# Placement of the layer-0 modulation chunks among the FFN hooks

A Trainium2 kernel in Tile, reviewed for correctness before it was run.

## The reference

~~~python
import math
import jax
import jax.numpy as jnp
from jax import lax
import numpy as np
D_MODEL = 1024
BATCH = 1
SEQ = 256
DEPTH = 2
GRID_W = 64
CTX_LEN = 256
D_FF = 2816
N_MOD = 9
NORM_EPS = 1e-6
NA_HEADS = 8
NA_HEAD_DIM = 32
NA_ROWS = 8
NA_COLS = 16
RET_HEADS = 4
RET_QK_DIM = 64
RET_V_DIM = 128
RET_CHUNK = 128
ROPE_BASE = 10000.0
S5_GROUPS = 16
S5_GROUP_CH = 16
S5_STATE = 64
NA_WIDTH = NA_HEADS * NA_HEAD_DIM
RET_QK_WIDTH = RET_HEADS * RET_QK_DIM
RET_V_WIDTH = RET_HEADS * RET_V_DIM
S5_WIDTH = S5_GROUPS * S5_GROUP_CH
MIX_WIDTH = NA_WIDTH + RET_V_WIDTH + S5_WIDTH
IN_SPLITS = (NA_WIDTH, NA_WIDTH, NA_WIDTH, RET_QK_WIDTH, RET_QK_WIDTH, RET_V_WIDTH, RET_V_WIDTH, S5_WIDTH)
IN_WIDTH = sum(IN_SPLITS)
kernel_name = "hybrid_natten_retnet_s5_macaron_block"
def rms_norm(x):
    xf = x.astype(jnp.float32)
    return (xf * lax.rsqrt(jnp.mean(xf * xf, axis=-1, keepdims=True) + NORM_EPS)).astype(x.dtype)
def modulate(h, shift, scale):
    return h * (1 + scale) + shift
def swiglu(h, w_in, w_out):
    a, b = jnp.split(h @ w_in, 2, axis=-1)
    return (jax.nn.silu(a) * b) @ w_out
def to_heads(z, n_heads):
    b, t, _ = z.shape
    return z.reshape(b, t, n_heads, -1).transpose(0, 2, 1, 3)
def from_heads(z):
    b, h, t, d = z.shape
    return z.transpose(0, 2, 1, 3).reshape(b, t, h * d)
def axial_rope(z):
    n, d = z.shape[-2], z.shape[-1]
    nf = d // 4
    inv = ROPE_BASE ** (-jnp.arange(nf, dtype=jnp.float32) / nf)
    t = jnp.arange(n)
    row = (t // GRID_W).astype(jnp.float32)
    col = (t % GRID_W).astype(jnp.float32)
    ang = jnp.concatenate([row[:, None] * inv, col[:, None] * inv], axis=-1)
    cos = jnp.cos(ang).astype(z.dtype)
    sin = jnp.sin(ang).astype(z.dtype)
    z1, z2 = jnp.split(z, 2, axis=-1)
    return jnp.concatenate([z1 * cos - z2 * sin, z1 * sin + z2 * cos], axis=-1)
def neighborhood_attention(q, k, v, kc, vc, rpb, rows):
    b, h, n, dh = q.shape
    kr = min(NA_ROWS, rows)
    qg = q.reshape(b, h, rows, GRID_W, dh)
    kg = k.reshape(b, h, rows, GRID_W, dh)
    vg = v.reshape(b, h, rows, GRID_W, dh)
    col_start = np.clip(np.arange(GRID_W) - NA_COLS // 2, 0, GRID_W - NA_COLS)
    col_idx = col_start[:, None] + np.arange(NA_COLS)[None, :]
    col_off = col_idx - np.arange(GRID_W)[:, None] + NA_COLS - 1
    scale = dh ** -0.5
    n_loc = kr * NA_COLS
    def one_row(r):
        rs = jnp.clip(r - kr // 2, 0, rows - kr)
        k_win = lax.dynamic_slice_in_dim(kg, rs, kr, axis=2)[:, :, :, col_idx]
        v_win = lax.dynamic_slice_in_dim(vg, rs, kr, axis=2)[:, :, :, col_idx]
        q_row = lax.dynamic_index_in_dim(qg, r, axis=2, keepdims=False)
        row_off = rs + jnp.arange(kr) - r + NA_ROWS - 1
        bias = jnp.transpose(rpb[:, row_off][:, :, col_off], (0, 2, 1, 3))
        s_loc = jnp.einsum('bhwd,bhiwjd->bhwij', q_row, k_win).astype(jnp.float32) * scale
        s_loc = s_loc + bias[None].astype(jnp.float32)
        s_ctx = jnp.einsum('bhwd,bhld->bhwl', q_row, kc).astype(jnp.float32) * scale
        s = jnp.concatenate([s_loc.reshape(b, h, GRID_W, n_loc), s_ctx], axis=-1)
        p = jax.nn.softmax(s, axis=-1).astype(v.dtype)
        p_loc = p[..., :n_loc].reshape(b, h, GRID_W, kr, NA_COLS)
        p_ctx = p[..., n_loc:]
        return (jnp.einsum('bhwij,bhiwjd->bhwd', p_loc, v_win)
                + jnp.einsum('bhwl,bhld->bhwd', p_ctx, vc))
    out = lax.map(one_row, jnp.arange(rows))
    return jnp.transpose(out, (1, 0, 3, 2, 4)).reshape(b, n, h * dh)
def context_attention(qc, kc, vc):
    scale = qc.shape[-1] ** -0.5
    s = jnp.einsum('bhqd,bhkd->bhqk', qc, kc).astype(jnp.float32) * scale
    p = jax.nn.softmax(s, axis=-1).astype(vc.dtype)
    return from_heads(jnp.einsum('bhqk,bhkd->bhqd', p, vc))
def retention_chunkwise(q, k, v, log_g, s0, inclusive):
    f32 = jnp.float32
    b, h, t, dk = q.shape
    dv = v.shape[-1]
    nc = t // RET_CHUNK
    qc = q.astype(f32).reshape(b, h, nc, RET_CHUNK, dk)
    kc = k.astype(f32).reshape(b, h, nc, RET_CHUNK, dk)
    vc = v.astype(f32).reshape(b, h, nc, RET_CHUNK, dv)
    pos = jnp.arange(RET_CHUNK, dtype=f32)
    diff = pos[:, None] - pos[None, :]
    mask = (diff >= 0) if inclusive else (diff > 0)
    lg = log_g[:, None, None]
    dmat = jnp.where(mask, jnp.exp(lg * jnp.where(mask, diff, 0.0)), 0.0)
    scores = jnp.einsum('bhnid,bhnjd->bhnij', qc, kc) * dmat[None, :, None]
    o_intra = jnp.einsum('bhnij,bhnjv->bhniv', scores, vc)
    w_end = jnp.exp(log_g[:, None] * (RET_CHUNK - 1 - pos))
    kv = jnp.einsum('bhnjd,hj,bhnjv->bhndv', kc, w_end, vc)
    g_chunk = jnp.exp(log_g * RET_CHUNK)[:, None, None]
    if s0 is None:
        s0 = jnp.zeros((b, h, dk, dv), f32)
    def step(s, kv_n):
        return g_chunk * s + kv_n, s
    s_last, s_prev = lax.scan(step, s0.astype(f32), jnp.moveaxis(kv, 2, 0))
    w_in = jnp.exp(log_g[:, None] * (pos + 1.0))
    o_cross = jnp.einsum('bhnid,nbhdv->bhniv', qc, s_prev) * w_in[None, :, None, :, None]
    return (o_intra + o_cross).reshape(b, h, t, dv), s_last
def retention_final_state(k, v, log_g):
    t = k.shape[2]
    w = jnp.exp(log_g[:, None] * (t - 1 - jnp.arange(t, dtype=jnp.float32)))
    return jnp.einsum('bhtd,ht,bhtv->bhdv', k.astype(jnp.float32), w, v.astype(jnp.float32))
def retention_output(o, gate, gn_gain):
    mu = jnp.mean(o, axis=-1, keepdims=True)
    var = jnp.mean(jnp.square(o - mu), axis=-1, keepdims=True)
    o = from_heads((o - mu) * lax.rsqrt(var + NORM_EPS)) * gn_gain.astype(jnp.float32)
    return (jax.nn.silu(gate.astype(jnp.float32)) * o).astype(gate.dtype)
def retention_mixer(q, k, v, gate, qc, kc, vc, gate_c, decay, gn_gain, need_ctx):
    log_g = jax.nn.log_sigmoid(decay.astype(jnp.float32))
    flip = lambda z: jnp.flip(z, axis=2)
    y_ctx = None
    if need_ctx:
        oc_f, s_f = retention_chunkwise(qc, kc, vc, log_g[0], None, True)
        oc_b, s_b = retention_chunkwise(flip(qc), flip(kc), flip(vc), log_g[1], None, False)
        y_ctx = retention_output(oc_f + flip(oc_b), gate_c, gn_gain)
    else:
        s_f = retention_final_state(kc, vc, log_g[0])
        s_b = retention_final_state(flip(kc), flip(vc), log_g[1])
    o_f, _ = retention_chunkwise(q, k, v, log_g[0], s_f, True)
    o_b, _ = retention_chunkwise(flip(q), flip(k), flip(v), log_g[1], s_b, False)
    y = retention_output(o_f + flip(o_b), gate, gn_gain)
    return y, y_ctx
def s5_discretize(a_re, a_im, log_dt, b_re, b_im):
    f32 = jnp.float32
    a_re = jnp.minimum(a_re.astype(f32), -1e-4)
    a_im = a_im.astype(f32)
    dt = jnp.exp(log_dt.astype(f32))[..., None]
    mag = jnp.exp(dt * a_re)
    ab_re = mag * jnp.cos(dt * a_im)
    ab_im = mag * jnp.sin(dt * a_im)
    den = a_re * a_re + a_im * a_im
    nr = ab_re - 1.0
    f_re = ((nr * a_re + ab_im * a_im) / den)[..., None]
    f_im = ((ab_im * a_re - nr * a_im) / den)[..., None]
    br = b_re.astype(f32)[None]
    bi = b_im.astype(f32)[None]
    bb_re = f_re * br - f_im * bi
    bb_im = f_re * bi + f_im * br
    return ab_re, ab_im, bb_re, bb_im
def _ssm_combine(e1, e2):
    ar1, ai1, br1, bi1 = e1
    ar2, ai2, br2, bi2 = e2
    return (ar1 * ar2 - ai1 * ai2,
            ar1 * ai2 + ai1 * ar2,
            ar2 * br1 - ai2 * bi1 + br2,
            ar2 * bi1 + ai2 * br1 + bi2)
def s5_scan(u, ab_re, ab_im, bb_re, bb_im, s0_re, s0_im):
    bu_re = jnp.einsum('tbgc,gpc->tbgp', u, bb_re)
    bu_im = jnp.einsum('tbgc,gpc->tbgp', u, bb_im)
    if s0_re is not None:
        bu_re = bu_re.at[0].add(ab_re * s0_re - ab_im * s0_im)
        bu_im = bu_im.at[0].add(ab_re * s0_im + ab_im * s0_re)
    shape = (u.shape[0], 1) + ab_re.shape
    a_re = jnp.broadcast_to(ab_re, shape)
    a_im = jnp.broadcast_to(ab_im, shape)
    _, _, x_re, x_im = lax.associative_scan(_ssm_combine, (a_re, a_im, bu_re, bu_im), axis=0)
    return x_re, x_im
def s5_readout(x_re, x_im, c_re, c_im):
    return (jnp.einsum('tbgp,gcp->tbgc', x_re, c_re.astype(jnp.float32))
            - jnp.einsum('tbgp,gcp->tbgc', x_im, c_im.astype(jnp.float32)))
def s5_glu(y, w_glu):
    a, g = jnp.split(jax.nn.gelu(y).astype(w_glu.dtype) @ w_glu, 2, axis=-1)
    return a * jax.nn.sigmoid(g)
def s5_mixer(u, uc, a_re, a_im, log_dt, b_re, b_im, c_re, c_im, d, w_glu, need_ctx):
    b, n, _ = u.shape
    l = uc.shape[1]
    ut = u.astype(jnp.float32).reshape(b, n, S5_GROUPS, S5_GROUP_CH).transpose(1, 0, 2, 3)
    uct = uc.astype(jnp.float32).reshape(b, l, S5_GROUPS, S5_GROUP_CH).transpose(1, 0, 2, 3)
    ab_re, ab_im, bb_re, bb_im = s5_discretize(a_re, a_im, log_dt, b_re, b_im)
    d_gc = d.astype(jnp.float32).reshape(S5_GROUPS, S5_GROUP_CH)
    y = ut * d_gc
    y_c = uct * d_gc if need_ctx else None
    for dn in range(2):
        fl = (lambda z: jnp.flip(z, axis=0)) if dn == 1 else (lambda z: z)
        xc_re, xc_im = s5_scan(fl(uct), ab_re[dn], ab_im[dn], bb_re[dn], bb_im[dn], None, None)
        x_re, x_im = s5_scan(fl(ut), ab_re[dn], ab_im[dn], bb_re[dn], bb_im[dn], xc_re[-1], xc_im[-1])
        y = y + fl(s5_readout(x_re, x_im, c_re[dn], c_im[dn]))
        if need_ctx:
            y_c = y_c + fl(s5_readout(xc_re, xc_im, c_re[dn], c_im[dn]))
    out = s5_glu(y.transpose(1, 0, 2, 3).reshape(b, n, S5_WIDTH), w_glu).astype(u.dtype)
    out_c = None
    if need_ctx:
        out_c = s5_glu(y_c.transpose(1, 0, 2, 3).reshape(b, l, S5_WIDTH), w_glu).astype(u.dtype)
    return out, out_c
def token_mixing(h, hc, w_in, na_q_gain, na_k_gain, na_rpb, ret_decay, ret_gn,
                 s5_a_re, s5_a_im, s5_log_dt, s5_b_re, s5_b_im, s5_c_re, s5_c_im, s5_d, s5_w_glu,
                 need_ctx):
    rows = h.shape[1] // GRID_W
    cuts = [int(v) for v in np.cumsum(IN_SPLITS)[:-1]]
    qa, ka, va, qb, kb, vb, gb, ub = jnp.split(h @ w_in, cuts, axis=-1)
    qa_c, ka_c, va_c, qb_c, kb_c, vb_c, gb_c, ub_c = jnp.split(hc @ w_in, cuts, axis=-1)
    qk_norm = lambda z, g: rms_norm(to_heads(z, NA_HEADS)) * g
    k_ac = qk_norm(ka_c, na_k_gain)
    v_ac = to_heads(va_c, NA_HEADS)
    y_a = neighborhood_attention(qk_norm(qa, na_q_gain), qk_norm(ka, na_k_gain),
                                 to_heads(va, NA_HEADS), k_ac, v_ac, na_rpb, rows)
    k_scale = RET_QK_DIM ** -0.5
    q_b = axial_rope(to_heads(qb, RET_HEADS))
    k_b = axial_rope(to_heads(kb, RET_HEADS)) * k_scale
    y_b, y_b_c = retention_mixer(q_b, k_b, to_heads(vb, RET_HEADS), gb,
                                 to_heads(qb_c, RET_HEADS), to_heads(kb_c, RET_HEADS) * k_scale,
                                 to_heads(vb_c, RET_HEADS), gb_c, ret_decay, ret_gn, need_ctx)
    y_c, y_c_c = s5_mixer(ub, ub_c, s5_a_re, s5_a_im, s5_log_dt, s5_b_re, s5_b_im,
                          s5_c_re, s5_c_im, s5_d, s5_w_glu, need_ctx)
    y = jnp.concatenate([y_a.astype(h.dtype), y_b.astype(h.dtype), y_c.astype(h.dtype)], axis=-1)
    y_ctx = None
    if need_ctx:
        y_a_c = context_attention(qk_norm(qa_c, na_q_gain), k_ac, v_ac)
        y_ctx = jnp.concatenate([y_a_c.astype(h.dtype), y_b_c.astype(h.dtype), y_c_c.astype(h.dtype)], axis=-1)
    return y, y_ctx
def setup_inputs(seed: int = 0) -> dict:
    key = jax.random.key(seed)
    ks = iter(jax.random.split(key, 32))
    f32 = jnp.float32
    D = D_MODEL
    def nrm(shape, s):
        return jax.random.normal(next(ks), shape, f32) * s
    x = nrm((BATCH, SEQ, D), 1.0)
    c = nrm((BATCH, D), 1.0)
    ctx = nrm((BATCH, CTX_LEN, D), 1.0)
    c_ctx = nrm((D,), 1.0)
    w_mod = nrm((DEPTH, D, N_MOD * D), 0.5 * D ** -0.5)
    b_mod = nrm((DEPTH, N_MOD * D), 0.02)
    ffn1_w_in = nrm((DEPTH, D, 2 * D_FF), D ** -0.5)
    ffn1_w_out = nrm((DEPTH, D_FF, D), D_FF ** -0.5)
    w_in = nrm((DEPTH, D, IN_WIDTH), D ** -0.5)
    w_out = nrm((DEPTH, MIX_WIDTH, D), MIX_WIDTH ** -0.5)
    na_q_gain = 1.0 + nrm((DEPTH, NA_HEAD_DIM), 0.05)
    na_k_gain = 1.0 + nrm((DEPTH, NA_HEAD_DIM), 0.05)
    na_rpb = nrm((DEPTH, NA_HEADS, 2 * NA_ROWS - 1, 2 * NA_COLS - 1), 0.2)
    ret_base = jnp.asarray(np.log(2.0 ** (5 + np.arange(RET_HEADS)) - 1.0), f32)
    ret_decay = ret_base + nrm((DEPTH, 2, RET_HEADS), 0.05)
    ret_gn = 1.0 + nrm((DEPTH, RET_V_WIDTH), 0.05)
    s5_a_re = -0.5 + nrm((DEPTH, 2, S5_GROUPS, S5_STATE), 0.01)
    s5_a_im = jnp.pi * jnp.arange(S5_STATE, dtype=f32) + nrm((DEPTH, 2, S5_GROUPS, S5_STATE), 0.01)
    s5_log_dt = jax.random.uniform(next(ks), (DEPTH, 2, S5_GROUPS), f32,
                                   minval=math.log(1e-3), maxval=math.log(1e-1))
    s5_b_re = nrm((DEPTH, S5_GROUPS, S5_STATE, S5_GROUP_CH), S5_GROUP_CH ** -0.5)
    s5_b_im = nrm((DEPTH, S5_GROUPS, S5_STATE, S5_GROUP_CH), S5_GROUP_CH ** -0.5)
    s5_c_re = nrm((DEPTH, 2, S5_GROUPS, S5_GROUP_CH, S5_STATE), S5_STATE ** -0.5)
    s5_c_im = nrm((DEPTH, 2, S5_GROUPS, S5_GROUP_CH, S5_STATE), S5_STATE ** -0.5)
    s5_d = nrm((DEPTH, S5_WIDTH), 0.5)
    s5_w_glu = nrm((DEPTH, S5_WIDTH, 2 * S5_WIDTH), S5_WIDTH ** -0.5)
    ffn2_w_in = nrm((DEPTH, D, 2 * D_FF), D ** -0.5)
    ffn2_w_out = nrm((DEPTH, D_FF, D), D_FF ** -0.5)
    return {"x": x, "c": c, "ctx": ctx, "c_ctx": c_ctx, "w_mod": w_mod, "b_mod": b_mod,
            "ffn1_w_in": ffn1_w_in, "ffn1_w_out": ffn1_w_out, "w_in": w_in, "w_out": w_out,
            "na_q_gain": na_q_gain, "na_k_gain": na_k_gain, "na_rpb": na_rpb,
            "ret_decay": ret_decay, "ret_gn": ret_gn,
            "s5_a_re": s5_a_re, "s5_a_im": s5_a_im, "s5_log_dt": s5_log_dt,
            "s5_b_re": s5_b_re, "s5_b_im": s5_b_im, "s5_c_re": s5_c_re, "s5_c_im": s5_c_im,
            "s5_d": s5_d, "s5_w_glu": s5_w_glu, "ffn2_w_in": ffn2_w_in, "ffn2_w_out": ffn2_w_out}
def reference(x, c, ctx, c_ctx, w_mod, b_mod, ffn1_w_in, ffn1_w_out, w_in, w_out,
              na_q_gain, na_k_gain, na_rpb, ret_decay, ret_gn,
              s5_a_re, s5_a_im, s5_log_dt, s5_b_re, s5_b_im, s5_c_re, s5_c_im, s5_d, s5_w_glu,
              ffn2_w_in, ffn2_w_out):
    xc = ctx
    sc = jax.nn.silu(c)[:, None, :]
    scc = jax.nn.silu(c_ctx)[None, None, :]
    for l in range(DEPTH):
        need_ctx = l < DEPTH - 1
        m = jnp.split(sc @ w_mod[l] + b_mod[l], N_MOD, axis=-1)
        mc = jnp.split(scc @ w_mod[l] + b_mod[l], N_MOD, axis=-1)
        x = x + 0.5 * m[2] * swiglu(modulate(rms_norm(x), m[0], m[1]), ffn1_w_in[l], ffn1_w_out[l])
        xc = xc + 0.5 * mc[2] * swiglu(modulate(rms_norm(xc), mc[0], mc[1]), ffn1_w_in[l], ffn1_w_out[l])
        y, y_ctx = token_mixing(modulate(rms_norm(x), m[3], m[4]), modulate(rms_norm(xc), mc[3], mc[4]),
                                w_in[l], na_q_gain[l], na_k_gain[l], na_rpb[l], ret_decay[l], ret_gn[l],
                                s5_a_re[l], s5_a_im[l], s5_log_dt[l], s5_b_re[l], s5_b_im[l],
                                s5_c_re[l], s5_c_im[l], s5_d[l], s5_w_glu[l], need_ctx)
        x = x + m[5] * (y @ w_out[l])
        x = x + 0.5 * m[8] * swiglu(modulate(rms_norm(x), m[6], m[7]), ffn2_w_in[l], ffn2_w_out[l])
        if need_ctx:
            xc = xc + mc[5] * (y_ctx @ w_out[l])
            xc = xc + 0.5 * mc[8] * swiglu(modulate(rms_norm(xc), mc[6], mc[7]), ffn2_w_in[l], ffn2_w_out[l])
    return x
_drawn_inputs = setup_inputs
def setup_inputs(seed=0):
    import zlib
    import numpy as np
    out = dict(_drawn_inputs(seed))
    spreads = {}
    factors = {'na_q_gain': 8.0,
     'na_k_gain': 8.0,
     'na_rpb': 25.56,
     'ret_gn': 5.791,
     's5_a_re': 64.0,
     's5_a_im': 30.824,
     's5_log_dt': 34.688,
     's5_b_re': 43.856,
     's5_b_im': 42.88,
     's5_c_re': 45.616,
     's5_c_im': 43.648}
    for name, (base, spread) in spreads.items():
        noise = np.random.default_rng([zlib.crc32(name.encode()), seed]).standard_normal(out[name].shape)
        drawn = base * np.exp(spread * noise) if base else spread * noise
        out[name] = jnp.asarray(drawn.astype(out[name].dtype))
    for name, factor in factors.items():
        out[name] = (out[name] * factor).astype(out[name].dtype)
    return out
~~~

## The kernel before

This version passed the check below.

Parts that the change does not touch are left out, as marked.

~~~python
import heapq
import math
import numpy as np
import concourse.bass as bass
import concourse.tile as tile
from concourse import mybir
F32 = mybir.dt.float32
F32R = mybir.dt.float32r
I32 = mybir.dt.int32
AF = mybir.ActivationFunctionType
ALU = mybir.AluOpType
AX = mybir.AxisListType
D = 1024
SEQ = 256
CTX = 256
T = SEQ + CTX
L = 2
DFF = 2816
NF = DFF // 128
ND = D // 128
HEAD = (1, 1, 1, 1, 2, 2)
PARTS = ((0, 6), (6, 12), (12, 18), (18, 22))
SPLIT = 6
EPS = 1e-6
GRID_W = 64
STREAMS = ((1, slice(0, 256)), (0, slice(256, 512)))
REST_PARTS = (("lgx", 24), ("wpos", 16), ("gn", 8), ("g2", 4), ("sel4", 4), ("swap", 128), ("rope", 512), ("s5raw", 96),
              ("s5d", 4), ("id32", 32))
REST = sum(n for _, n in REST_PARTS)
PERM = np.concatenate([np.arange(s, 256, 4) for s in range(4)])
# ... lines 31 to 146 left out
class Sched:
    WINDOW, BOOST = 2500, 0
# ... lines 149 to 232 left out
    LAG = dict(PEPE=0, PEACT=267, PEDVE=196, PEPOOL=230, ACTPE=261, ACTACT=100, ACTDVE=131, ACTPOOL=218, DVEPE=257, DVEACT=130,
               DVEDVE=100, DVEPOOL=155, POOLPE=203, POOLACT=75, POOLDVE=65, POOLPOOL=100)
# ... lines 235 to 285 left out
        byprio = sorted(range(len(ops)), key=lambda i: (ops[i].base, i))
        for r, i in enumerate(byprio):
            ops[i].rank = r
        safe = self.profile([ops[i] for i in byprio])
        for o in ops:
            o.nd = len(o.deps)
            o.ready = 0.0
            for d in o.deps:
                ops[d].users.append(o.i)
        free = {k: v[0] for k, v in self.pools.items() if v[0]}
        engs = ("PE", "ACT", "DVE", "POOL", "SP")
        clock = dict.fromkeys(engs, 0.0)
        avail = {e: [] for e in engs}
        for o in ops:
            if o.nd == 0:
                heapq.heappush(avail[o.key], (o.prio, o.i))
        done = [False] * len(ops)
        oldest = front = 0
        pe = [i for i in byprio if ops[i].key == "PE"]
        table = [None]
        order = []
        releases = []
        slots = {k: [(0.0, i) for i in range(n)] for k, n in free.items()}
        dma = dge = 0.0
        now = 0.0
        port = 0.0
        strips, mode, held = set(), None, []
        left = len(ops)
        while left:
            while releases and releases[0][0] <= now:
                at, k, slot = heapq.heappop(releases)
                free[k] += 1
                heapq.heappush(slots[k], (at, slot))
            while oldest < len(byprio) and done[byprio[oldest]]:
                oldest += 1
            first = ops[byprio[min(oldest, len(byprio) - 1)]].base
            while front < len(pe) and done[pe[front]]:
                front += 1
            reach = ops[pe[min(front, len(pe) - 1)]].base
            nxt = None
            moved = False
            for e in engs:
                if clock[e] > now:
                    nxt = clock[e] if nxt is None else min(nxt, clock[e])
                    continue
                skipped, pick = [], None
                if e == "PE" and held:
                    pick = held.pop(0)
                while avail[e] and pick is None:
                    p, i = heapq.heappop(avail[e])
                    o = ops[i]
                    if done[i] or p != o.prio:
                        continue
                    if o.base > first + self.WINDOW or o.base > reach + o.near:
                        skipped.append((p, i))
                        if len(skipped) > 400:
                            break
                        continue
                    if o.ready > now:
                        skipped.append((p, i))
                        nxt = o.ready if nxt is None else min(nxt, o.ready)
                        if len(skipped) > 400:
                            break
                        continue
                    need = {}
                    for t in o.tiles:
                        if t.real is None and t.pool in free:
                            for q in t.pools:
                                need[q] = need.get(q, 0) + 1
                    if any(free[k] < c or not self.fits(safe[k], oldest, o.rank, c, k) for k, c in need.items()):
                        skipped.append((p, i))
                        if len(skipped) > 400:
                            break
                        continue
                    pick = o
                    break
                for s in skipped:
                    heapq.heappush(avail[e], s)
                if pick is None:
                    continue
                o = pick
                moved = True
                for t in o.tiles:
                    if t.real is None:
                        t.real = True
                        if t.pool == "bank":
                            for i in t.ops:
                                x = ops[i]
                                if not done[i]:
                                    x.prio -= self.BOOST
                                    if x.nd == 0 and x is not o:
                                        heapq.heappush(avail[x.key], (x.prio, i))
                        if t.pool in free:
                            for q in t.pools:
                                free[q] -= 1
                                t.slot[q] = heapq.heappop(slots[q])[1]
                                safe[q][:t.first] += 1
                c = o.cost
                wait = 0.0
                if o.port:
                    wait = max(0.0, port - now)
                    port = now + wait + max(20.0, c - 60)
                    c += wait
                if e == "PE":
                    held += o.group or []
                    if o.mode != mode:
                        c += 140.0
                        mode = o.mode
                    if o.strip is None or o.strip in strips:
                        strips = set()
                    elif strips:
                        c = 14.0
                    if o.strip is not None:
                        strips.add(o.strip)
                if o.table and o.table != table[0]:
                    c += 1283
                    table[0] = o.table
                o.start = now
                if o.method.startswith("dma"):
                    dge = max(now + c, dge) + (640 if o.tiles[-1].pool != "raw" and len(o.tiles) > 1 else 465)
                    dma = max(dge + 650, dma) + (o.lat - 2100.0)
                    end = dma + 1400.0
                    clock[e] = now + c
                    fin = end
                else:
                    clock[e] = now + c
                    fin = now + c + o.lat
                o.end = fin
                nxt = clock[e] if nxt is None else min(nxt, clock[e])
                done[o.i] = True
                left -= 1
                order.append(o)
                for u in o.users:
                    x = ops[u]
                    x.nd -= 1
                    lag = fin if e == "SP" else now + c + self.LAG.get(e + x.key, 150)
                    x.ready = max(x.ready, lag)
                    if x.nd == 0:
                        heapq.heappush(avail[x.key], (x.prio, x.i))
                for t in o.tiles:
                    t.left -= 1
                    if t.left == 0 and t.pool in free:
                        for q in t.pools:
                            heapq.heappush(releases, (fin, q, t.slot[q]))
                            safe[q][:t.last + 1] -= 1
            if moved:
                continue
            if releases:
                nxt = releases[0][0] if nxt is None else min(nxt, releases[0][0])
            if nxt is None or nxt <= now:
                raise RuntimeError("no instruction can start")
            now = nxt
        self.makespan = max(clock.values())
        self.busy = {e: sum(o.cost for o in ops if o.key == e) for e in engs}
        return order
    def profile(self, ops):
        out = {k: np.zeros(len(ops) + 1, np.int32) for k, v in self.pools.items() if v[0]}
        last, begun = {}, set()
        for r, o in enumerate(ops):
            for t in o.tiles:
                last[t] = r
        for r, o in enumerate(ops):
            for t in o.tiles:
                if t not in begun and t.pool in out:
                    begun.add(t)
                    t.first, t.last = r, last[t]
                    for q in t.pools:
                        out[q][r:last[t] + 1] += 1
        for k, v in out.items():
            i = int(v.argmax())
            assert v[i] <= self.pools[k][0], (k, v[i], ops[i].i, [t.name for t in last if t.pool == k and t.first <= i <= last[t]])
        return out
    def fits(self, held, oldest, rank, n, k):
        return rank <= oldest or held[oldest:rank].max() + n <= self.pools[k][0]
    def issue(self, order):
        for t in {t for o in order for t in o.tiles}:
            t.real = None
        idle = 0.0
        for o in order:
            for t in o.tiles:
                if t.real is None:
                    t.real = self.pools[t.pool][1](t.shape, t.dtype, t.name, t.slot.get(t.pool))
                    if t.pool == "bank" and o.key == "PE":
                        self.fill(t.real, o.start - idle, o.start)
            if o.key == "PE":
                idle = o.start + o.cost
            a = [x.real() if isinstance(x, V) else x for x in o.args]
            k = {n: x.real() if isinstance(x, V) else x for n, x in o.kw.items()}
            getattr(getattr(self.nc, o.eng), o.method)(*a, **k)
    FILL, SLOW, HALF = 700.0, 10000.0, 2
    def fill(self, bank, gap, at):
        if gap < self.FILL or self.spare.t.real is None:
            return
        w = self.spare.t.real
        n = int((gap - 250.0) / 220.0)
        for _ in range(n // self.HALF if at < self.SLOW else n):
            self.nc.tensor.matmul(bank[:, :128], w, w, start=True, stop=True)
class Block:
    NPAGES, NPAIRS, AHEAD, NEAR, MODNEAR, FIRST, MOD, TAB, CUT = 40, 23, 1000, 250, 700, 300, 0, 900, 2
    ORDER = ["aarsarssarrarsrsaasrsaarsarsarrrgr", "rasarsarsasrasrasrrarsrssrgrrr"]
    PLAN = ({0: [(0, 2), ("t", 0)], 2: [(0, 3)], 3: [(0, 4, 5, 6, 7)]},
            {0: [(0, 8), (1, 0)], 1: [(1, 1)], 2: [(1, 2)], 3: [(1, 3)]},
            {0: [(1, 4), ("t", 1)], 1: [(1, 5)], 2: [(1, 6)], 3: [(1, 7, 8)]})
    MARK = (0, 0, 1, 2, 3, 4)
    LIMITS = dict(s5z=1, s5y=1, sc=2, pt=2, glu=2, nabias=2, rkt=1, rab=1, qs=4, ks=4, raw=3, whi=2, wlo=2,
                  wmod=2)
    def __init__(self, tc, ctx, I, O):
        self.I, self.O = I, O
        s = self.nc = Sched(tc.nc)
        const = ctx.enter_context(tc.tile_pool(name="const", bufs=1))
        wp = ctx.enter_context(tc.tile_pool(name="wp", bufs=1))
        pg = ctx.enter_context(tc.tile_pool(name="pg", bufs=1))
        self.sm = ctx.enter_context(tc.tile_pool(name="sm", bufs=1))
        ps = ctx.enter_context(tc.tile_pool(name="ps", bufs=1, space=bass.MemoryType.PSUM))
        def tagged(pool, tag, bufs):
            s.pool(tag, bufs, lambda sh, dt, nm, i: pool.tile(list(sh), dt, name=nm, tag=f"{tag}{i}", bufs=1))
        self.tagged = tagged
        s.pool("const", None, lambda sh, dt, nm, i: const.tile(list(sh), dt, name=nm))
        tagged(pg, "page", self.NPAGES)
        tagged(ps, "bank", 8)
        tagged(wp, "pair", self.NPAIRS)
    def keep(self, shape, name, dtype=F32):
        return self.nc.tile("const", shape, dtype, name)
    def page(self, name, dtype=F32):
        return self.limited(self.nc.tile("page", [128, 512], dtype, name))
    def pair(self, name, dtype=F32):
        return self.limited(self.nc.tile("pair", [128, 1024], dtype, name))
    def parts(self, name):
        t = self.pair(name, F32R)
        return t[:, :512], t[:, 512:]
    def bank(self, name):
        return self.limited(self.nc.tile("bank", [128, 512], F32, name))
    def limited(self, t):
        limit = self.LIMITS.get(t.t.name)
        if limit:
            self.nc.pools.setdefault(f"most_{t.t.name}", [limit, None])
            t.t.pools.append(f"most_{t.t.name}")
        return t
    def small(self, shape, name, dtype=F32, bufs=4):
        key = f"sm_{name}_{'x'.join(map(str, shape))}"
        if key not in self.nc.pools:
            self.tagged(self.sm, key, bufs)
        return self.nc.tile(key, shape, dtype, name)
    def later(self, n):
        self.nc.shift = n
    def raw(self, src, n=1024):
        t = self.pair("raw")
        self.nc.sync.dma_start(t[:, :n], src)
        return t
    def unit(self, src, n=1024, w=128, pages=False, at=None):
        nc, out = self.nc, []
        nc.ahead, nc.fixed = 0 if pages else self.AHEAD, at
        if pages and at is None:
            nc.near = self.NEAR
        for o in range(0, n, 512) if pages else (0,):
            if pages:
                m, r, hi, lo = 512, self.page("eraw"), self.page("ehi", F32R), self.page("elo", F32R)
            else:
                m = n
                r, hi, lo = [self.pair(x, y)[:, :m] for x, y in (("raw", F32), ("whi", F32R), ("wlo", F32R))]
            nc.sync.dma_start(r, src[:, o:o + m])
            c = m // self.cut if m > 512 else m
            for p in range(0, m, c):
                nc.scalar.copy(hi[:, p:p + c], r[:, p:p + c])
                nc.vector.tensor_tensor(lo[:, p:p + c], r[:, p:p + c], hi[:, p:p + c].bitcast(F32), op=ALU.subtract)
            out += [(hi[:, c:c + w], lo[:, c:c + w]) for c in range(0, m, w)]
        nc.ahead, nc.fixed, nc.near = 0, None, nc.WINDOW
        return out
    def mm3(self, out, a, b, first, last):
        mm = self.nc.tensor.matmul
        mm(out, a[0], b[0], start=first, stop=False)
        mm(out, a[0], b[1], start=False, stop=False)
        mm(out, a[1], b[0], start=False, stop=last)
    def split(self, src, hi, lo):
        self.nc.scalar.copy(hi, src)
        self.nc.vector.tensor_tensor(lo, src, hi.bitcast(F32), op=ALU.subtract)
    def begin(self):
        nc, I = self.nc, self.I
        a = self.keep([128, 292], "first")
        nc.sync.dma_start(a, I["first"])
        self.mhalf = nc.spare = self.keep([128, 128], "mhalf")
        self.ident = a[:, 0:128]
        cc = a[:, 128:144].rearrange("p (k r) -> p k r", k=8)
        self.bmod = a[:, 144:288].rearrange("p (l c d) -> p l c d", l=L, c=9)
        self.selm = a[:, 288:292]
        self.sc = self.keep([128, 8, 32], "sc")
        nc.vector.memset(self.mhalf, -0.5)
        nc.vector.memset(self.sc, 0.0)
        t = self.small([128, 1], "silu0")
        nc.scalar.activation(t, self.mhalf[:, 0:1], AF.Silu)
        nc.scalar.activation(self.sc[:, :, 0:2], cc, AF.Silu)
        self.ones = self.keep([128, 1], "ones")
        nc.vector.memset(self.ones, 1.0)
        self.junk = self.keep([128, 1024], "junk", mybir.dt.bfloat16)
        self.mcol = [[self.keep([128, 8, 2], f"mcol{l}_{c}") for c in range(9)] for l in range(L)]
        self.x = [self.keep([128, 512], f"x{d}") for d in range(ND)]
    def rest(self):
        o = self.keep([128, REST], "rest")
        self.nc.sync.dma_start(o, self.I["rest"]).deps.append(self.urgent)
        self.small_in = {}
        at = 0
        for name, n in REST_PARTS:
            self.small_in[name] = o[:, at:at + n]
            at += n
    def load_x(self):
        for d in range(ND):
            self.nc.sync.dma_start(self.x[d], self.I["xt"][d])
    def mod_first(self):
        nc = self.nc
        self.marks = []
        d0 = 0
        for nd in HEAD:
            n = 128 * nd
            acc = self.bank("modacc")
            w = [[self.page("wmod0") for kh in range(2)] for _ in range(2 * nd)]
            for i in range(2 * nd):
                for kh in range(2):
                    self.urgent = nc.sync.dma_start(w[i][kh], self.I["w_mod0"][d0 * 4 + i * 2 + kh]).i
            for i in range(4):
                def quarter():
                    for kh in range(2):
                        for c in range(2):
                            r = 64 * c + 32 * kh
                            o = ((i * nd) % 2 * 2 + c * nd) * 128 if nd == 1 else c * n
                            nc.tensor.matmul(acc[r:r + 32, :n], self.sc[:, 4 * kh + i], w[i * nd // 2][kh][:, o:o + n],
                                             start=i == 0, stop=i == 3)
                nc.together(quarter)
            self.marks.append(nc.ops[-1].i + 0.5)
            rows = self.page("modrows")
            nc.scalar.copy(rows[:, :n], acc[:, :n])
            tr = self.bank("modtr")
            for j in range(nd):
                nc.tensor.matmul(tr[:, 4 * j:4 * j + 4], rows[:, j * 128:(j + 1) * 128], self.selm, start=True, stop=True)
            for c in range(2):
                bm = self.bmod[:, 0, c, d0:d0 + nd].unsqueeze(2).to_broadcast([128, nd, 2])
                nc.vector.scalar_tensor_tensor(self.mcol[0][c][:, d0:d0 + nd],
                                               tr[:, :4 * nd].rearrange("p (j c r) -> p j c r", j=nd, c=2)[:, :, c],
                                               float(c), bm, op0=ALU.add, op1=ALU.add)
            d0 += nd
    def mod_rows(self):
        nc = self.nc
        self.crow = [self.pair("crow") for r in range(2)]
        for r in range(2):
            for hf in range(2):
                b = self.bank("crow")
                for k in range(4):
                    nc.tensor.transpose(b[:, k * 128:(k + 1) * 128],
                                        self.sc[:, 4 * hf + k, r:r + 1].to_broadcast([128, 128]), self.ident)
                nc.scalar.copy(self.crow[r][:, hf * 512:(hf + 1) * 512], b)
    def mod(self, l, ch):
        nc = self.nc
        m = self.mcol[l][ch]
        n = 1 if l == L - 1 and ch > 4 else 2
        for d in range(ND):
            w = self.pair("wmod")
            dma = nc.sync.dma_start(w, self.I["w_mod"][l, ch, d])
            dma.near = self.MODNEAR
            dma.deps.append(self.urgent)
            for r in range(n):
                nc.vector.scalar_tensor_tensor(self.junk, w, 1.0, self.crow[r], op0=ALU.mult, op1=ALU.mult,
                                               accum_out=m[:, d, r:r + 1])
        m = m[:, :, :n]
        bm = self.bmod[:, l, ch].unsqueeze(2).to_broadcast([128, 8, n])
        nc.vector.scalar_tensor_tensor(m, m, 1.0 if ch in (1, 4, 7) else 0.0, bm, op0=ALU.add, op1=ALU.add)
        if ch in (2, 8):
            nc.vector.tensor_scalar(m, m, 0.5, None, op0=ALU.mult)
    def square(self, d, sl):
        nc = self.nc
        if d == 0:
            self.sq, self.sq_last = self.page("sqacc"), []
            nc.scalar.activation(self.sq[:, sl], self.x[d][:, sl], AF.Square)
            return
        s = self.page("sq")
        nc.scalar.activation(s[:, sl], self.x[d][:, sl], AF.Square)
        if d < ND - 1:
            (nc.vector if self.starting else nc.gpsimd).tensor_tensor(self.sq[:, sl], self.sq[:, sl], s[:, sl], op=ALU.add)
        else:
            nc.vector.tensor_tensor(self.sq[:, sl], self.sq[:, sl], s[:, sl], op=ALU.add)
            self.sq_last.append(sl)
    def rsqrt(self, out, src, n):
        self.nc.gpsimd.tensor_tensor(out, src, self.mhalf[:, :n], op=ALU.pow)
    def norm_sums(self):
        nc = self.nc
        out = []
        for lsl in self.sq_last:
            t0, nt = lsl.start // 128, (lsl.stop - lsl.start) // 128
            sb = self.bank("nsum")
            for t in range(nt):
                sl = slice((t0 + t) * 128, (t0 + t + 1) * 128)
                nc.tensor.matmul(sb[:, t:t + 1], self.sq[:, sl], self.ones, start=True, stop=True)
            v = self.small([128, 4], "nv")
            r = self.small([128, 4], "nr")
            nc.vector.tensor_scalar(v[:, :nt], sb[:, :nt], 1.0 / D, EPS, op0=ALU.mult, op1=ALU.add)
            self.rsqrt(r[:, :nt], v[:, :nt], nt)
            rb = self.bank("nrb")
            for t in range(nt):
                nc.tensor.transpose(rb[:, (t0 + t) * 128:(t0 + t + 1) * 128], r[:, t:t + 1].to_broadcast([128, 128]),
                                    self.ident)
            out.append((lsl, rb))
        return out
    def norm(self, l, sh, streams, sums=None):
        nc = self.nc
# ... lines 688 to 769 left out
    def vexp(self, x, shape):
# ... lines 771 to 774 left out
        M = 12582912.0
# ... lines 776 to 800 left out
    def s5_discretize(self):
        nc = self.nc
        S = [128, L, 2, 8]
        V = nc.vector
# ... lines 805 to 821 left out
        M = 12582912.0
# ... lines 823 to 885 left out
    def s5_tables(self, l):
        nc = self.nc
        V = nc.vector
        dcol = self.small_in["s5d"][:, 2 * l:2 * l + 2]
        B = self.page("s5b").rearrange("p (r q c) -> p r q c", r=2, q=8)
        C = [self.page("s5cc").rearrange("p (d q c) -> p d q c", d=2, q=8) for r in range(2)]
# ... lines 892 to 896 left out
        C = [C[0], ci]
        f = [self.fz[r][:, l].unsqueeze(3).to_broadcast([128, 2, 8, 32]) for r in range(2)]
        bd = [B[:, r].unsqueeze(1).to_broadcast([128, 2, 8, 32]) for r in range(2)]
        BB = []
# ... lines 901 to 919 left out
        for q in range(8):
# ... lines 921 to 924 left out
            G = self.page("s5g")
            E = self.page("s5e")
# ... lines 927 to 942 left out
            W = self.page("s5w")
# ... lines 944 to 987 left out
        for tl in range(2):
            for d in range(2):
                P = self.pair("s5p").rearrange("p (r q n) -> p r q n", r=2, q=4)
# ... lines 991 to 1000 left out
    def s5(self, l, ub, tab, need):
        nc = self.nc
        V, G, A = nc.vector, nc.gpsimd, nc.scalar
# ... lines 1004 to 1019 left out
        for tl in range(2):
            yb = self.bank("s5y")
            for pp in range(4):
# ... lines 1023 to 1025 left out
                P = [tab["P"][2 * tl + d][:, :, pp] for d in range(2)]
# ... lines 1027 to 1058 left out
                X = self.page("s5x")
# ... lines 1060 to 1122 left out
    def attention(self, l, h, y, need):
        nc = self.nc
        V, A = nc.vector, nc.scalar
# ... lines 1126 to 1245 left out
    def ret_consts(self):
        nc = self.nc
        V = nc.vector
        S = [128, L, 2, 6]
# ... lines 1250 to 1267 left out
    def ret_tables(self, l):
        nc = self.nc
        V, A = nc.vector, nc.scalar
# ... lines 1271 to 1283 left out
    def retention(self, l, h, y, need):
        nc = self.nc
        V, A, G = nc.vector, nc.scalar, nc.gpsimd
# ... lines 1287 to 1365 left out
    def ret_head(self, l, h, y, tabs, need, hd, q_, k_, vc, st, g):
        nc = self.nc
        V, A, G = nc.vector, nc.scalar, nc.gpsimd
# ... lines 1369 to 1444 left out
def record(b):
# ... lines 1446 to 1478 left out
    def hooks(i):
        if i == 1:
            b.later(b.MOD)
            b.mod_rows()
            b.later(0)
        return {k: [tables(c[1]) if c[0] == "t" else mod(*c) for c in v] for k, v in b.PLAN[i].items()}
    b.ffn(0, "f1", 0, STREAMS, sq, hooks(0), sums)
    b.nc.floor = 0
# ... lines 1487 to 1492 left out
def layout(inp):
# ... lines 1494 to 1537 left out
    o["na_gain"] = np.tile(g.transpose(1, 0, 2), (4, 1, 1))
# ... lines 1539 to 1560 left out
    o["rope"] = np.stack([np.tile(cos, (4, 1)), np.tile(np.concatenate([-sin, sin]), (2, 1))], 1)
# ... lines 1562 to 1564 left out
    o["ret_pr"] = np.tile(np.concatenate([tok + 1, 256 - tok]).astype(f32), (128, 1))
# ... lines 1566 to 1572 left out
_ORDER = ["first", "xt", "rest", "w_mod0", "w_mod", "f1_in", "f1_out", "f2_in", "f2_out", "w_t", "w_va", "w_vb", "w_out", "w_glu",
          "s5_b", "s5_c", "na_bias", "ret_pa", "ret_pb", "ret_pr"]
def kernel(**inputs):
# ... lines 1576 to 1579 left out
    I = {}
    for k in _ORDER:
        I[k] = nc.dram_tensor(f"in_{k}", arrays[k].shape, mybir.dt.from_np(arrays[k].dtype), kind="ExternalInput").ap()
    O = {"out": nc.dram_tensor("out", (ND, 128, SEQ), F32, kind="ExternalOutput").ap()}
# ... lines 1584 to 1590 left out
~~~

## The change

Apart from layer 0's chunks 0 and 1, the kernel computes its modulation vectors chunk by chunk on VectorE, as side work hung on hook points of the FFN phases that `PLAN` lists. This version moves layer 0's last chunk, the gate of the second FFN, from the first hook of that FFN to the end of the list at hook 3 of the first FFN. All remaining layer-0 chunks then run in one stretch against the first copy of the broadcast conditioning rows. The second FFN of layer 0 carries only layer-1 chunks.

~~~diff
--- before.py
+++ after.py
@@ -482,10 +482,10 @@
             self.nc.tensor.matmul(bank[:, :128], w, w, start=True, stop=True)
 class Block:
     NPAGES, NPAIRS, AHEAD, NEAR, MODNEAR, FIRST, MOD, TAB, CUT = 40, 23, 1000, 250, 700, 300, 0, 900, 2
     ORDER = ["aarsarssarrarsrsaasrsaarsarsarrrgr", "rasarsarsasrasrasrrarsrssrgrrr"]
-    PLAN = ({0: [(0, 2), ("t", 0)], 2: [(0, 3)], 3: [(0, 4, 5, 6, 7)]},
-            {0: [(0, 8), (1, 0)], 1: [(1, 1)], 2: [(1, 2)], 3: [(1, 3)]},
+    PLAN = ({0: [(0, 2), ("t", 0)], 2: [(0, 3)], 3: [(0, 4, 5, 6, 7, 8)]},
+            {0: [(1, 0)], 1: [(1, 1)], 2: [(1, 2)], 3: [(1, 3)]},
             {0: [(1, 4), ("t", 1)], 1: [(1, 5)], 2: [(1, 6)], 3: [(1, 7, 8)]})
     MARK = (0, 0, 1, 2, 3, 4)
     LIMITS = dict(s5z=1, s5y=1, sc=2, pt=2, glu=2, nabias=2, rkt=1, rab=1, qs=4, ks=4, raw=3, whi=2, wlo=2,
                   wmod=2)
~~~

## The check

The check is the build for the chip, then a run in the instruction-level simulator with its race detector on. The run must end, and the outputs must be finite and agree with the reference within bounds. The ways it can end:

A. it passes
B. a data race: two accesses to the same memory (SBUF, PSUM or DRAM) that nothing orders, a PSUM bank conflict among them
C. a semaphore race: a wait that different increments can meet, or an increment or clear that is not ordered with a wait and can change what the wait sees
D. deadlock or hang: instructions wait on each other for ever, whether the build finds the cycle, the simulator stops, or the run times out
E. NaN or inf turns up in an output or on the way
F. wrong values: finite, but they differ from the reference by more than the check allows
G. a read of memory that was never written or still holds another tile's data, or an access out of bounds
H. the build refuses the kernel: no space, an operand or instruction that the hardware rules do not allow, or a check of the builder such as low-precision accumulation
I. the chip stops the program with an error

## The review, before the run

**What moves.** One call, `mod(0, 8)`, is recorded earlier. It is 8 DMAs, 16 accumulating `scalar_tensor_tensor` operations, one bias add and one multiply by 0.5, or 26 operations. No shape, tile name or arithmetic changes.

**Source rows.** `mod` reads `self.crow[r]`. In the part shown, `mod_rows` is called only when `i == 1`, so the moved call could seem to run before the rows exist. However, `PLAN[0]` already ran `(0, 2)`, `(0, 3)` and `(0, 4, 5, 6, 7)` in the version that passed. An earlier `mod_rows` call must therefore sit in the part left out. The moved call uses that first copy directly after chunk 7 and extends the life of its two pairs by 25 operations. The second copy now serves `(1, 0)` first.

**Destination.** `mcol[0][8]` is a constant tile with its own memory. It is the gate of the second FFN, so its reader is recorded after hook 3. Write before read still holds, and the dependency now has more slack. `n` is 2 for layer 0, so both streams are filled.

**Plan format.** The tuple passes through `mod(*c)`. Tuples with several chunks already exist, such as `(1, 7, 8)`. `[(1, 0)]` is still a list of tuples.

**Weight buffers.** `wmod` comes from the pair pool and is capped by `wmod=2`. In recorded order each tile lives from one DMA to its two VectorE readers, so chunk 8 adds the same occupancy as chunk 7. The DMA keeps `dma.near = self.MODNEAR` and its dependency on `self.urgent`.

**Scratch.** `self.junk` is overwritten by every accumulating operation, all of them on VectorE, as before. Nothing reads it.

**Slot accounting, the least trusted place.** `profile` asserts that base-order occupancy fits 23 pairs, 40 pages and the named limits. Two extra pairs of `crow` for 25 operations could raise a peak if other long-lived pairs begin in that stretch.

The candidates are the four `s5p` pairs of `("t", 0)`, if the shift `TAB` = 900 moves their base. An FFN column costs roughly 48 input matmuls, 24 output matmuls and about 15 load, split and activation operations. A six-column part is then around 500 operations, and hook 3 lies about 1500 after hook 0, not counting the table operations themselves. Tables shifted by 900 should end before hook 3, so their alignment with the moved code does not change. If the shift affects only priority, program order makes the peak the same as chunk 7's. Mixing work recorded after hook 3 shifts along with the insertion. After hook 0 of the second FFN the indices are back where they were. The shift code is not shown, so a small risk remains.

**Scheduler deadlock.** An operation starts early only if `fits` leaves room for everything older, and the oldest operation is always admitted. The `near` test cannot block the oldest operation, because `reach` is the base of the oldest unfinished PE operation. A slot is reused only after `t.left == 0`, so accessors of the old tile precede the new tile in issue order. Each slot is its own one-buffer tag.

**Space.** Pages take 80 KiB and pairs 92 KiB per partition, plus constants and small tiles. The Trainium skill's SBUF page gives about 208 KiB usable. The sizes do not change.

**PSUM.** `mod` uses no bank. Timing may move some `fill` matmuls. They write a new bank before its first PE operation, whose group opens with its own start.

**Races.** Tile derives the semaphores from tile accesses in the new issue order. No manual synchronization is touched.

**Numerics.** Each column is the same 1024-term dot product in the same order, followed by the same bias and 0.5.

**Uninitialised reads.** `accum_out` fills both columns for every `d` before the in-place bias add reads them.

Chances: A 89%, B 1%, C 0.5%, D 2%, E 0.5%, F 1.5%, G 1%, H 4%, I 0.5%.

Forecast: A.

## The result

The version passed the check. It also gave the right result on a Trainium2 chip.

## An earlier try

An earlier version of this change read memory that it had not written, or went out of bounds:

~~~text
RuntimeError: Attempt to read data for sbuf tensor mcol0_8_7473 (id: 1218) accessed memory that's uninitialized
~~~

From that version to this one:

~~~diff
--- before.py
+++ after.py
@@ -477,20 +477,20 @@
         if gap < self.FILL or self.spare.t.real is None:
             return
         w = self.spare.t.real
         n = int((gap - 250.0) / 220.0)
         for _ in range(n // self.HALF if at < self.SLOW else n):
             self.nc.tensor.matmul(bank[:, :128], w, w, start=True, stop=True)
 class Block:
     NPAGES, NPAIRS, AHEAD, NEAR, MODNEAR, FIRST, MOD, TAB, CUT = 40, 23, 1000, 250, 700, 300, 0, 900, 2
     ORDER = ["aarsarssarrarsrsaasrsaarsarsarrrgr", "rasarsarsasrasrasrrarsrssrgrrr"]
-    PLAN = ({0: [(0, 2), ("t", 0)], 2: [(0, 3)], 3: [(0, 4, 5, 6, 7)]},
-            {0: [(1, 0)], 1: [(0, 8), (1, 1)], 2: [(1, 2)], 3: [(1, 3)]},
+    PLAN = ({0: [(0, 2), ("t", 0)], 2: [(0, 3)], 3: [(0, 4, 5, 6, 7, 8)]},
+            {0: [(1, 0)], 1: [(1, 1)], 2: [(1, 2)], 3: [(1, 3)]},
             {0: [(1, 4), ("t", 1)], 1: [(1, 5)], 2: [(1, 6)], 3: [(1, 7, 8)]})
     MARK = (0, 0, 1, 2, 3, 4)
     LIMITS = dict(s5z=1, s5y=1, sc=2, pt=2, glu=2, nabias=2, rkt=1, rab=1, qs=4, ks=4, raw=3, whi=2, wlo=2,
                   wmod=2)
     def __init__(self, tc, ctx, I, O):
         self.I, self.O = I, O
         s = self.nc = Sched(tc.nc)
         const = ctx.enter_context(tc.tile_pool(name="const", bufs=1))
         wp = ctx.enter_context(tc.tile_pool(name="wp", bufs=1))
~~~

## Why

The risk in moving `mod(0, 8)` is a deadline. `self.mcol[0][8]` is a `const` tile that is written by `mod` and read as the gate of layer 0's second FFN, `mc[8]` and `m[8]` in the reference. All of `mod`'s operations must be recorded before the first operation that reads the tile.

The earlier try decides where that deadline lies. It recorded `(0, 8)` at `1: [(0, 8), (1, 1)]` and stopped with "Attempt to read data for sbuf tensor mcol0_8_7473 (id: 1218) accessed memory that's uninitialized". The version before the change had it at `0: [(0, 8), (1, 0)]` and passed. The first reader is therefore recorded after the work of hook 0 and before the chunk was complete at hook 1.

The name `mcol0_8` identifies the tile of layer 0, chunk 8. The present version records the write at hook 3 of `PLAN[0]`, which `b.ffn(0, "f1", 0, STREAMS, sq, hooks(0), sums)` uses. That is an FFN earlier, well before the deadline.

Why a late write is fatal follows from the scheduler. It issues an operation only when `o.nd` has reached zero, and `o.nd` counts `o.deps`. A reader recorded after the writer can wait for it. A reader recorded earlier has nothing to wait for, because the write lies in its future. Tile then derives its synchronisation from the order in which it is handed the instructions, so it cannot repair this. The lines that fill `deps` are left out, but the message fits this account.

The same placement was already in use for layer 1. `3: [(1, 7, 8)]` in `PLAN[2]` writes the second FFN's gate at the last hook of an earlier FFN. The change gives layer 0 the same pattern.

The source rows hold as well. `mod` reads `self.crow[r]` when it is recorded, and `mod_rows` replaces that list at `if i == 1:`. At hook 3 of `PLAN[0]` the moved call uses the same rows as chunks 4 to 7, which worked before. Both sets come from the same `self.sc`, so the values do not depend on which set is read.

Slots hold too. The moved call adds 26 operations: 8 DMAs, 16 accumulating operations, the bias add and the halving. It lengthens the life of the two first `crow` pairs by nearly that stretch. `profile` asserts `v[i] <= self.pools[k][0]`, so a base order that needs more than 23 pairs, or breaks `wmod=2`, stops the build. The build went through.

The numbers are unchanged. Each column is the same `accum_out` product over the same weights, then the same bias add. `if ch in (2, 8):` still halves it once, and `n` is 2 in both places because `l == L - 1` is false for layer 0.

The evidence leaves some things open. The exact reader of `mcol[0][8]` lies in lines left out. That `PLAN[1]` serves layer 0's second FFN is inferred from its contents and from the earlier failure; that `PLAN[2]` serves layer 1's first FFN is inferred from its contents. How near the pair pool comes to 23, and whether the move saves time, are not shown. No run with the chunk at hook 0, 1 or 2 of the first FFN is shown.

## On a chip

The Trainium skill's VectorE page says that a `[P,1]` statistic used as the next VectorE instruction's scalar operand, or the tail of a tile just written, can be read stale on silicon without a semaphore. The bias add after the `accum_out` writes is also a read after a write on one engine; its wait is left to Tile, and the change does not touch it. Here the version also gave the right result on a Trainium2 chip; how far it was from the error bound there is not shown.

## The review in hindsight

The forecast was right. The step that decided it was "It is the gate of the second FFN, so its reader is recorded after hook 3", together with the remark that the dependency "now has more slack". The earlier try confirms that this dependency was the real hazard: a write recorded one hook too late made the same tile an uninitialised read.

Slot accounting was called "the least trusted place" and H got 4%, while G got 1%. The one failure shown, that of the earlier try, was G, but that try recorded the write later than the version that passed. This version records it earlier, so the low weight on G was not a mistake.

`PLAN[2]` offered further support, since `(1, 7, 8)` already computes the other layer's second gate at hook 3 of an earlier FFN. The review cited that entry only for its tuple format.

The estimate of about 500 operations per part agrees with `PARTS`, `ND` and the three matmuls of `mm3`, but the FFN's own code is left out and nothing shown confirms it. An overflow of the pools would have been refused by the `assert` in `profile`; that it did not fire is known only from the result.

## What to carry to other kernels

When side work is moved between hook points, find the first recorded reader of each tile it writes and check that the whole write is recorded before it. A scheduler that works from recorded dependencies cannot make a reader wait for a write recorded later; here one hook too late gave an uninitialised read, and a place an FFN earlier passed. Then check the other end: the sources must exist at the new place, and their longer lives must still fit the pools.
